# A change to a kernel

A Trainium2 kernel in raw Bass. Each change is traced through the code before it is run; then its result is given, and at the end why.

## The inputs

From the reference program:

~~~python
D_MODEL = 1024
BATCH = 1
SEQ = 512
DEPTH = 2
N_EVEN = (DEPTH + 1) // 2
N_ODD = DEPTH // 2
GDN_HEAD_DIM = 128
GDN_WIDTH = D_MODEL // 2
GDN_HEADS = GDN_WIDTH // GDN_HEAD_DIM
CONV_K = 4
CHUNK = 64
S5_WIDTH = D_MODEL - GDN_WIDTH
S5_GROUP = 16
S5_GROUPS = S5_WIDTH // S5_GROUP
S5_STATE = 64
SB_HEAD_DIM = 128
SB_HEADS = D_MODEL // SB_HEAD_DIM
QBLOCK = 128
FFN_HIDDEN = -(-8 * D_MODEL // (3 * 256)) * 256
EVEN_IN = 4 * GDN_WIDTH + 2 * GDN_HEADS + S5_WIDTH
NORM_EPS = 1e-6
kernel_name = "hybrid_gdn_s5_stickbreak_adaln"
~~~

The reference program's inputs, by name, type and shape:

~~~text
x: float32 [1, 512, 1024]
c: float32 [1, 1024]
ada_w: float32 [2, 1024, 6144]
ada_b: float32 [2, 6144]
norm_mix_w: float32 [2, 1024]
norm_ffn_w: float32 [2, 1024]
ffn_w_in: float32 [2, 1024, 5632]
ffn_w_out: float32 [2, 2816, 1024]
hy_w_in: float32 [1, 1024, 2568]
hy_conv_w: float32 [1, 4, 1536]
hy_a_log: float32 [1, 4]
hy_dt_bias: float32 [1, 4]
hy_head_norm_w: float32 [1, 128]
s5_lam_re: float32 [1, 32, 64]
s5_lam_im: float32 [1, 32, 64]
s5_log_dt: float32 [1, 32]
s5_b_re: float32 [1, 32, 64, 16]
s5_b_im: float32 [1, 32, 64, 16]
s5_c_re: float32 [1, 32, 16, 64]
s5_c_im: float32 [1, 32, 16, 64]
s5_d: float32 [1, 512]
s5_glu_w: float32 [1, 512, 512]
s5_glu_b: float32 [1, 512]
hy_w_out: float32 [1, 1024, 1024]
sb_w_in: float32 [1, 1024, 3072]
sb_w_out: float32 [1, 1024, 1024]
final_norm_w: float32 [1024]
~~~

## The kernel

This version passes the check below. Parts that the changes do not touch are left out, as marked.

~~~python
from contextlib import ExitStack
import numpy as np
import concourse.bass as bass
from concourse import mybir
F32 = mybir.dt.float32
F32R = mybir.dt.float32r
I32 = mybir.dt.int32
ALU = mybir.AluOpType
ACT = mybir.ActivationFunctionType
AX = mybir.AxisListType
P = 128
T = 512
# ... lines 13 to 42 left out
PI_1 = 6.28125
PI_2 = float(np.float32(0.0019350051879882812))
PI_3 = TWO_PI - PI_1 - PI_2
PI_BELOW = float(np.nextafter(np.float32(np.pi), np.float32(0)))
LN2_1, LN2_2 = 0.693359375, -2.12194440e-4
ROUND = 12582912.0
Z_OFF = (0, T, 2 * T, T + 384)
Z_BANK, Z_COL = tuple(o // T for o in Z_OFF), tuple(o % T for o in Z_OFF)
def trunk(nc, x, c, ada_w, ada_b, norm_mix_w, norm_ffn_w, ffn_w_in, ffn_w_out, hy_w_in, hy_conv_w,
          hy_a_log, hy_dt_bias, hy_head_norm_w, s5_lam_re, s5_lam_im, s5_log_dt, s5_b_re, s5_b_im,
          s5_c_re, s5_c_im, s5_d, s5_glu_w, s5_glu_b, hy_w_out, sb_w_in, sb_w_out, final_norm_w,
          out):
    ctx = ExitStack()
    with ctx:
        base = -(-nc.sbuf_base // 64) * 64
        def at(name, offset, shape, dt=F32):
            return nc.alloc_sbuf_tensor_at(name, shape, dt, offset=base + round(offset * KB))
        h = at("h", 0, [P, KT, T])
        raw = [at(f"raw{s}", 16 + 8 * s, [P, 2048]) for s in range(2)]
        whi = [at(f"whi{s}", 32 + 8 * s, [P, 2048], F32R) for s in range(2)]
        wlo = [at(f"wlo{s}", 48 + 8 * s, [P, 2048], F32R) for s in range(2)]
        hn_hi = at("hn_hi", 64, [P, KT, T], F32R)
        hn_lo = at("hn_lo", 80, [P, KT, T], F32R)
        gs_hi, gs_lo = at("gs_hi", 116, [P, KT, T], F32R), at("gs_lo", 162, [P, KT, T], F32R)
        ff_hi = at("ff_hi", 96, [P, 12, T], F32R)
        ff_lo = at("ff_lo", 120, [P, 12, T], F32R)
        ada1_in = [at(f"ada1_in{s}", 144 + 12 * s, [P, 3072]) for s in range(2)]
        ada1_acc = at("ada1_acc", 168, [P, 3072])
        qk_fold = at("qk_fold", 177.625, [P, 64])
        norm_fold = at("norm_fold", 180.5, [P, KT + 1, 16])
        x_tok = at("x_tok", 64, [P, TT, D])
        x_sq = at("x_sq", 154, [P, TT, D])
        x_n = at("x_n", 120, [P, KT, T])
        lam_raw = at("lam_raw", 182, [16, 4, P])
        ada_first = [at(f"ada_first{g}", o, [P, 4, D]) for g, o in enumerate((48, 96, 138, 80))]
        w_in = [at(f"w_in{n}", o, [P, PAIRS // 2, P]) for n, o in enumerate((104, 108, 138, 142))]
        b_re, b_im = (at(n, 112 + i, [P, PAIRS, GH]) for i, n in enumerate(("b_re", "b_im")))
        c_re, nc_re, nc_im = (at(n, 114 + i, [P, PAIRS, GH])
                              for i, n in enumerate(("c_re", "nc_re", "nc_im")))
        bb_re, bb_im = (at(n, 117 + i, [P, PAIRS, GH]) for i, n in enumerate(("bb_re", "bb_im")))
        w_ba = at("w_ba", 119, [P, KT, 8])
        w_ba_both = at("w_ba_both", 119.25, [P, KT, 16], F32R)
        w_ba_hi, w_ba_lo = w_ba_both[:, :, 0:8], w_ba_both[:, :, 8:16]
        u_perm = at("u_perm", 96, [P, 4, SC, NC])
        v_re = at("v_re", 120, [P, PAIRS, SC + 1, GH])
        v_im = at("v_im", 129, [P, PAIRS, SC + 1, GH])
        m_in = at("m_in", 138, [P, G, P])
        u_rows = at("u_rows", 154, [P, G, NC])
        m_pair, u_pair = (t[:, :, :].rearrange("p (i two) m -> p i two m", two=2) for t in (m_in, u_rows))
        wt_re = at("wt_re", 178, [P, PAIRS, SC, GH])
        wt_im = at("wt_im", 162, [P, PAIRS, SC, GH])
        s_re, s_im = at("s_re", 162, [P, PAIRS, NC]), at("s_im", 166, [P, PAIRS, NC])
        c_raw = at("c_raw", 170, [P, 2, 4, P])
        v_t = at("v_t", 186, [P, 6, SC + 1, GH])
        wt_t = at("wt_t", 186, [P, 1024])
        scan_a, scan_b = at("scan_a", 170, [P, 49 * PAIRS]), at("scan_b", 173.125, [P, 49 * PAIRS])
        pw_re, pw_im = (at(n, 176.25 + 0.5625 * i, [P, SC + 1, PAIRS])
                        for i, n in enumerate(("pw_re", "pw_im")))
        f_co = at("f_co", 177.375, [P, 2, PAIRS])
        scan_re = at("scan_re", 186, [P, PAIRS, 7, 7])
        y_s5 = at("y_s5", 162, [P, 4, SC, NC])
        ys_hi, ys_lo = at("ys_hi", 154, [P, 4, T], F32R), at("ys_lo", 182, [P, 4, T], F32R)
        ada0_in = [at(f"ada0_in{s}", 178 + 4 * s, [P, 1024]) for s in range(2)]
        ada0_acc = [at("ada0_acc0", 186, [P, 1024]), at("ada0_acc1", 194.5, [P, 1024])]
# ... lines 107 to 113 stand in the diff
            return at(name, offset, [P, NH, TT, P])
        cq, ck, cv = (conv[:, w_, :, :].rearrange("p h (c i) -> p h c i", c=TT) for w_ in range(3))
        dec, LT, k_tok, qdT = gdn("dec", 64), gdn("LT", 72), gdn("k_tok", 80), gdn("qdT", 88)
        attnT, rk_tok, kd_tok, v_tok = dec, k_tok, gdn("kd_tok", 96), cv
        def diagonal(name, offset):
            return at(name, offset, [P, NH, TT, 64])
        Da, DaT, Db, DbT, X = (diagonal(n, o) for n, o in (("Da", 108), ("DaT", 104), ("Db", 136),
                                                           ("DbT", 144), ("X", 60)))
        XT, Z = diagonal("XT", 108), diagonal("Z", 136)
        XTF, vn, wT = gdn("XTF", 120), gdn("vn", 104), gdn("wT", 144)
        o_n, o_z = gdn("o_n", 120), at("o_z", 128, [P, NH, T])
        mo_hi, mo_lo = at("mo_hi", 72, [P, NH, T], F32R), at("mo_lo", 80, [P, NH, T], F32R)
        sb_qk = at("sb_qk", 144, [P, 2, 4, T])
        sb_v = at("sb_v", 160, [P, TT, 4, P])
        zb = [at("zb0", 168, [P, 1280]), at("zb1", 136, [P, 1280])]
        e_b = at("e_b", 173, [P, 1280])
        sq_b = at("sq_b", 173, [P, T])
        e_7 = at("e_7", 152, [P, 1280])
        sp_hi, sp_lo = at("sp_hi", 178, [P, 1280], F32R), at("sp_lo", 183, [P, 1280], F32R)
        w_b = at("w_b", 112, [P, 1280])
        later = at("later", 141, [P, 640])
        later_hi, later_lo = at("later_hi", 194.5, [P, 640], F32R), at("later_lo", 197, [P, 640], F32R)
        ones_r, tril_r = at("ones_r", 117, [P, P], F32R), at("tril_r", 117.5, [P, P], F32R)
        ident_r, below_r = at("ident_r", 118, [P, P], F32R), at("below_r", 118.5, [P, P], F32R)
        out_tok = at("out_tok", 64, [P, TT, D])
        cursor = [190.0]
        def small(name, shape, dt=F32):
            t = at(name, cursor[0], shape, dt)
            cursor[0] += -(-int(np.prod(shape[1:])) // 8) * 8 * 4 / KB
            return t
        ident, ones, triu, tril, below = (small(n, [P, P])
                                          for n in ("ident", "ones", "triu", "tril", "below"))
        bd_lower = small("bd_lower", [P, P])
        level = [small(f"level{i}", [P, P]) for i in range(3)]
        tmp = [small(f"tmp{i}", [P, T]) for i in range(2)]
        S = at("S", 194.5, [P, NH, P])
        sq = small("sq", [P, T])
        skip = at("skip", 194.5, [GH, G, GH])
        sq_sum = small("sq_sum", [P, T])
        diag = small("diag", [P, TT, P])
        vec_a, vec_b = at("vec_a", 174.0, [96, P]), at("vec_b", 174.5, [93, P])
        ba_row = at("ba_row", 136, [16, T])
        vb = small("vb", [P, 93])
        ada_bias = small("ada_bias", [P, 96])
        mod = small("mod", [P, 96])
        c_col, c_act = small("c_col", [P, 8]), small("c_act", [P, 8])
        n_scale = small("n_scale", [P, KT])
        cst = small("cst", [P, 2])
        shift_bias = small("shift_bias", [P, 2])
        ss, rstd = small("ss", [P, TT]), small("rstd", [P, TT])
        ba = small("ba", [P, TT, 8])
        beta, g_log, gc, gc_exp, k_fac, s_fac = (small(n, [P, TT, NH]) for n in (
            "beta", "g_log", "gc", "gc_exp", "k_fac", "s_fac"))
        g_t = [at(f"g_t{i}", 177.5 + 0.0625 * i, [P, TT, NH]) for i in range(2)]
        neg_a, dt_b = small("neg_a", [P, NH]), small("dt_b", [P, NH])
        k_root, k_gain, k_minus, q_eps = (small(n, [P, NH, TT]) for n in (
            "k_root", "k_gain", "k_minus", "q_eps"))
        o_ss, o_rn = small("o_ss", [P, NH, TT]), small("o_rn", [P, NH, TT])
        bd_upper = small("bd_upper", [P, P])
        ba_fold = at("ba_fold", 119.75, [16, 8])
        fold_sum, mod_fold = small("fold_sum", [P, 32]), small("mod_fold", [P, 96])
        lam = at("lam", 184, [P, 12, PAIRS])
        q_pw = at("q_pw", 200.5, [P, 2, SC, PAIRS])
        g_tq = at("g_tq", 176.0, [P, 4, PAIRS])
# ... lines 178 to 206 left out
        vec_t, vec_ready, c_ready = sem("vectors_turned"), sem("vectors_ready"), sem("c_ready_then_mod_folded")
# ... lines 208 to 217 left out
        ada_used, mod_sum, mod_done = sem("ada_tiles_used"), sem("mod_summed"), sem("mod_ready")
# ... lines 219 to 299 left out
        def _(sp):
            def load_slot(n, s, views, first=False):
                if not first:
                    sp.wait_ge(lo_done, n - 1)
                for dst, src in views:
                    sp.dma_start(dst, src).then_inc(raw_in[s], 16)
# ... lines 306 to 312 left out
            def ada0_tile(part, t):
                n = 8 * (part - 2) + t
                if n >= 2:
                    sp.wait_ge(ada_used, n - 1)
                src = ada_w[0].rearrange("(p t) n -> p t n", t=8)[:, t, part * D:(part + 1) * D]
                sp.dma_start(ada0_in[n % 2][:, :], src).then_inc(ada0_ld[n % 2], 16)
            x_rows = x[0].rearrange("(t p) d -> p t d", p=P)
            for t in range(TT):
                sp.dma_start(x_tok[:, t, :], x_rows[:, t, :]).then_inc(x_in, 16)
            w = hy_w_in[0]
            U0 = 4 * W + 2 * NH
            for g in range(8):
                rows = ada_w[0].rearrange("(p t) n -> p t n", t=8)[:, 2 * (g % 4):2 * (g % 4) + 2, :]
                sp.dma_start(ada_first[g // 2][:, 2 * (g % 2):2 * (g % 2) + 2, :],
                             rows[:, :, (g // 4) * D:(g // 4 + 1) * D]).then_inc(first_ld[g], 16)
                if g == 3:
                    load_slot(0, 0, cols(w, U0)(0), first=True)
            load_slot(1, 1, cols(w, U0 + 256)(1), first=True)
            sp.wait_ge(rows_sum, 1)
            for par in range(2):
                rows = slice(64 * par, 64 * par + 64)
                for dst, src in ((b_re, s5_b_re), (b_im, s5_b_im)):
                    sp.dma_start(dst[rows, :, :], src[0].rearrange("(i two) p h -> two p i h", two=2)[par])\
                        .then_inc(bc_in, 16)
            for part, src in enumerate((s5_c_re, s5_c_im)):
                rows = src[0].rearrange("(q g) h p -> (g h) q p", q=4)
                for two in range(2):
                    sp.dma_start(c_raw[:, part, :, 64 * two:64 * two + 64], rows).then_inc(c_raw_in, 16)
            for s in range(2):
                load_slot(2 + s, s, cols(w, 256 * s)(s))
            sp.wait_ge(hn_done, KT)
            sp.dma_start(skip[:, :, :].rearrange("p g h -> p (g h)"), s5_d.to_broadcast([GH, W]))\
              .then_inc(skip_in, 16)
            for t in range(4):
                sp.wait_ge(block_free, B_U + t + 1)
                sp.dma_start(u_dram[:, t * P:(t + 1) * P, :].rearrange("j p c -> p j c"),
                             u_perm[:, t, :, :]).then_inc(u_out, 16)
            load_slot(4, 0, cols(w, 256 * 2)(0))
            sp.wait_ge(u_out, 64)
            for j in range(SC):
                sp.dma_start(u_rows[j * GH:(j + 1) * GH, :, :],
                             u_dram[j].rearrange("(g h) c -> h g c", h=GH)).then_inc(u_in, 16)
            for n in range(5, 8):
                load_slot(n, n % 2, cols(w, 256 * (n - 2))(n % 2))
            sp.wait_ge(v_done, 1)
            for t in range(8):
                ada0_tile(2, t)
                if t % 4 == 3:
                    load_slot(8 + t // 4, t // 4, cols(w, 256 * (6 + t // 4))(t // 4))
            for t in range(2):
                ada0_tile(3, t)
            sp.wait_ge(k_done, 8)
            sp.wait_ge(skip_done, 1)
            for j in range(1, SC):
                sp.dma_start(m_in[j * GH:(j + 1) * GH, :, j * GH:P],
                             m_in[0:GH, :, 0:P - j * GH]).then_inc(m_done, 16)
            for t in range(2, 4):
                ada0_tile(3, t)
            for s in range(2):
                load_slot(10 + s, s, cols(s5_glu_w[0], 256 * s, k=4)(s))
            for t in range(4, 8):
                ada0_tile(3, t)
            for t in range(2):
                ada0_tile(4, t)
            def scale_tile(t):
                if t >= 5:
                    sp.wait_ge(ada_used, 16 + t - 2)
                src = ada_w[0].rearrange("(p t) n -> p t n", t=8)[:, t, 4 * D:5 * D]
                sp.dma_start(scale_in[(t - 2) % 3][:, :], src).then_inc(first_ld[(t - 2) % 3], 16)
            sp.wait_ge(p_done, 8)
# ... lines 383 to 396 stand in the diff
                load_slot(12 + s, s, cols(hy_w_out[0], 256 * s)(s))
            for s in range(2):
                load_slot(14 + s, s, cols(hy_w_out[0], 512 + 256 * s)(s))
            sp.wait_ge(o_done, NH)
            for s in range(2):
                sp.dma_start(gate_in[s][:, :, :], ada_w[0].rearrange("(p t) n -> p t n", t=8)[
                    :, 4 * s:4 * s + 4, 5 * D:6 * D]).then_inc(gate_ld[s], 16)
            def ffn(layer, slot):
                first = 0
                for half, n_f in enumerate(HALVES):
                    def in_slots(i):
                        for s in range(2):
                            b = (slot + s) % 2
                            sp.wait_ge(lo_done, slot + 2 * i + s - 1)
                            dst = raw[b][:, :].rearrange("p (k two m) -> p k two m", k=KT, two=2)
                            for two in range(2):
                                src = ffn_w_in[layer][:, bass.ds(two * F + (first + s) * P + i * 256, P)]
                                sp.dma_start(dst[:, :, two, :], src.rearrange("(k p) m -> p k m", p=P))\
                                  .then_inc(raw_in[b], 16)
                    with sp.Fori(0, n_f // 2) as i:
                        in_slots(i)
                    slot += n_f
                    rows = ffn_w_out[layer][first * P:(first + n_f) * P, :]
                    with sp.Fori(0, 2) as i:
                        for s in range(4):
                            b = (slot + s) % 2
                            load_slot(slot + 4 * i + s, b, cols(rows, 512 * i + 128 * s, k=n_f, width=P)(b))
                    slot += 8
                    first += n_f
            ffn(0, 16)
            with sp.Fori(0, 2) as i:
                for pair in range(2):
                    for kind in range(3):
                        s = (3 * pair + kind) % 2
                        load_slot(54 + 6 * i + 3 * pair + kind, s,
                                  cols(sb_w_in[0], kind * D + 256 * pair + 512 * i)(s))
            early, late = sb_w_out[0][0:6 * P, :], sb_w_out[0][6 * P:8 * P, :]
            with sp.Fori(0, 2) as i:
                for s in range(2):
                    load_slot(66 + 2 * i + s, s, cols(early, 512 * i + 256 * s, k=6)(s))
            load_slot(70, 0, cols(late, 0, k=2, width=1024)(0))
            ffn(1, 71)
            for t in range(TT):
                if t < 3:
                    sp.wait_ge(tok_dve, t + 1)
                else:
                    sp.wait_ge(tok_act, 1)
                sp.dma_start(out[0].rearrange("(t p) d -> p t d", p=P)[:, t, :],
                             out_tok[:, t, :]).then_inc(out_sem, 16)
            sp.wait_ge(out_sem, 16 * TT)
        @block.tensor
        def _(pe):
            def pass3(o, lh, ll, rh, rl, first, last):
                pe.matmul(o, lh, rh, start=first, stop=False)
                pe.matmul(o, lh, rl, start=False, stop=False)
                return pe.matmul(o, ll, rh, start=False, stop=last)
            def gemm(b, s, j, rhs_hi, rhs_lo, k_tiles=KT, width=256, units=1, last_tile=None, between=None):
                mh = whi[s][:, 0:k_tiles * width].rearrange("p (k m) -> p k m", k=k_tiles)
                ml = wlo[s][:, 0:k_tiles * width].rearrange("p (k m) -> p k m", k=k_tiles)
                c0, c1 = j * P, (j + 1) * P
                for k in range(k_tiles):
                    if last_tile is not None and k == k_tiles - 1:
                        pe.wait_ge(block_free, last_tile)
                    last = pass3(bank[b][:, :], mh[:, k, c0:c1], ml[:, k, c0:c1],
                                 rhs_hi[:, k, :], rhs_lo[:, k, :], k == 0, k == k_tiles - 1)
# ... lines 462 to 542 left out
            def folded_parts(b, part, parts, fold):
                pe.wait_ge(c_ready, 1 + fold)
# ... lines 545 to 570 left out
            pe.wait_ge(c_ready, 1)
# ... lines 572 to 753 left out
                for o, rows, i, g in lanes(r):
                    pe.matmul(o[:, 0:wide * NC].rearrange("p (a c) -> p a c", c=NC)[:, :, 1:NC],
                              v_re[rows, i, 1:SC + 1, :], s_re[rows, i:i + wide, 0:NC - 1],
                              start=False, stop=False)
                for o, rows, i, g in lanes(r):
                    last = pe.matmul(o[:, 0:wide * NC].rearrange("p (a c) -> p a c", c=NC)[:, :, 1:NC],
                                     v_im[rows, i, 1:SC + 1, :], s_im[rows, i:i + wide, 0:NC - 1],
                                     start=False, stop=True)
                    if r == 7:
                        last.then_inc(p_sum, 1)
            for hd in range(NH):
                pe.wait_ge(dat_done, 2 * hd + 2)
                wait_drained(pe, "l", hd)
                mul_pair("d2", hd, DaT, Da)
                mul_pair("d2t", hd, Da, DaT)
            for hd in range(NH):
                wait_drained(pe, "d2t", hd)
                pe.wait_ge(x0_done, hd + 1)
                mul_pair("x1", hd, DbT, X)
            for hd in range(NH):
                wait_drained(pe, "d2", hd)
                mul_pair("d4", hd, DbT, Db)
                mul_pair("d4t", hd, Db, DbT)
            for hd in range(NH):
                wait_drained(pe, "d4t", hd)
                wait_drained(pe, "x1", hd)
                mul_pair("x2", hd, DaT, X)
            for hd in range(NH):
                wait_drained(pe, "d4", hd)
                mul_pair("d8t", hd, Da, DaT)
            for hd in range(NH):
                wait_drained(pe, "d8t", hd)
                wait_drained(pe, "x2", hd)
                mul_pair("x3", hd, DbT, X)
            for hd in range(NH):
                wait_drained(pe, "x3", hd)
                pair("xt", hd, block_of(X), eye_block)
            for lv in range(2):
                for hd in range(NH):
                    wait_drained(pe, "xt" if lv == 0 else "xc0", hd)
                    pair(f"z{lv}", hd, lt_block, block_of(X))
                if lv == 1:
                    pe.wait_ge(ys_done, 1)
                    four_blocks(10, B_GLU, ys_hi, ys_lo, k_tiles=4)
                for hd in range(NH):
                    wait_drained(pe, f"z{lv}", hd)
                    if lv > 0:
                        wait_drained(pe, "xtc0", hd)
                    mul_pair(f"xc{lv}", hd, XT, Z)
                for hd in range(NH):
                    mul_pair(f"xtc{lv}", hd, Z, XT)
            for hd in range(NH):
                wait_drained(pe, "xc1", hd)
                product("z2", hd, lambda o, c_: pe.matmul(
                    o[64:P, 0:64], LT[0:64, hd, c_, 64:P], X[0:64, hd, c_, :], start=True, stop=True))
            for hd in range(NH):
                wait_drained(pe, "z2", hd)
                wait_drained(pe, "xtc1", hd)
                product("xtc2", hd, lambda o, c_: pe.matmul(
                    o[0:64, 64:P], Z[64:P, hd, c_, :], XTF[64:P, hd, c_, 64:P], start=True, stop=True))
            pe.wait_ge(xt_zero, 1)
            for hd in range(NH):
                wait_drained(pe, "xtc2", hd)
                wait_drained(pe, "vt", hd)
# ... lines 818 to 824 stand in the diff
            for c_ in range(TT):
                for hd in range(NH):
                    if c_ == 0:
                        pe.wait_ge(qd_done, hd + 1)
                        wait_drained(pe, "at", hd)
                        wait_drained(pe, "u", hd)
                        wait_drained(pe, "w", hd)
                        pe.wait_ge(kd_done, hd + 1)
                        pe.wait_ge(block_free, B_OUT0)
                    else:
                        wait_drained(pe, f"s{c_ - 1}", hd)
                        product(f"ws{c_}", hd, lambda o, _: pe.matmul(
                            o, wT[:, hd, c_, :], S[:, hd, :], start=True, stop=True), n=1)
                        pe.matmul(bank[hd][:, c_ * P:(c_ + 1) * P], qdT[:, hd, c_, :], S[:, hd, :],
                                  start=True, stop=False)
                for hd in range(NH):
                    if c_ > 0:
                        wait_drained(pe, f"ws{c_}", hd)
                    last = pe.matmul(bank[hd][:, c_ * P:(c_ + 1) * P], attnT[:, hd, c_, :],
                                     vn[:, hd, c_, :], start=(c_ == 0), stop=True)
                    if c_ == TT - 1:
                        last.then_inc(o_done, 1)
                    else:
                        product(f"s{c_}", hd, lambda o, _: pe.matmul(
                            o, kd_tok[:, hd, c_, :], vn[:, hd, c_, :], start=True, stop=True), n=1)
            def mixed(r, ks):
                s, j = (r // 2) % 2, r % 2
                b = 4 + r if r < 4 else r - 4
                mh = whi[s][:, :].rearrange("p (k m) -> p k m", k=KT)
                ml = wlo[s][:, :].rearrange("p (k m) -> p k m", k=KT)
                for k in ks:
                    hi_, lo_ = (mo_hi, mo_lo) if k < 4 else (ys_hi, ys_lo)
                    last = pass3(bank[b][:, :], mh[:, k, j * P:(j + 1) * P], ml[:, k, j * P:(j + 1) * P],
                                 hi_[:, k % 4, :], lo_[:, k % 4, :], k == 4, k == 3)
                return last
            gdn_half, s5_half = (0, 1, 2, 3), (4, 5, 6, 7)
            pe.wait_ge(mix_s5, 4)
            slot_ready(12)
            for r in range(4):
                if r == 2:
                    for hd in range(NH):
                        pe.wait_ge(on_done, hd + 1)
                        for c_ in range(TT):
                            last = pe.transpose(bank[hd][:, c_ * P:(c_ + 1) * P], o_n[:, hd, c_, :], ident[:, :])
                        last.then_inc(o_turned, 1)
                    slot_ready(13)
                pe.wait_ge(drained[r], RING_USES[r])
                mixed(r, s5_half)
            pe.wait_ge(mo_done, NH)
            for r in range(4):
                mixed(r, gdn_half).then_inc(block_done, 1)
            for r in range(4, 8):
                if r % 2 == 0:
                    slot_ready(12 + r // 2)
                mixed(r, s5_half + gdn_half).then_inc(block_done, 1)
            def to_tokens(k):
                pe.wait_ge(h_scaled, 8 * 4 + k + 1)
                if k >= 2:
                    pe.wait_ge(fin_copied, k - 1)
                for t in range(TT):
                    last = pe.transpose(bank[4 + k % 2][:, t * P:(t + 1) * P],
                                        tmp[k % 2][:, t * P:(t + 1) * P], ident[:, :])
                last.then_inc(fin_t, 1)
            def gate_part(k):
# ... lines 889 to 1099 left out
        def _(act):
            count = [0]
            def step(ins):
                count[0] += 1
                ins.then_inc(act_step, 1)
                act.wait_ge(act_step, count[0])
# ... lines 1106 to 1137 left out
            act.activation(c_act[:, :], c_col[:, :], ACT.Silu).then_inc(c_ready, 1)
# ... lines 1139 to 1538 left out
        def _(dve):
            count = [0]
            def step(ins):
                count[0] += 1
                ins.then_inc(dve_step, 1)
                dve.wait_ge(dve_step, count[0])
# ... lines 1545 to 1577 left out
            def fold(acc, part=0, parts=1):
                for n in range(parts):
                    last = dve.tensor_reduce(mod_fold[:, 32 * (part + n):32 * (part + n) + 32],
                                             acc[:, n * D:(n + 1) * D].rearrange("p (j a) -> p j a", a=32),
                                             AX.X, ADD, apply_transpose=True)
                return last
# ... lines 1584 to 1591 left out
            def ada0_tile(part, t):
                n = 8 * (part - 2) + t
                acc = scale_acc if part == 4 else ada0_acc[part % 2]
# ... lines 1595 to 1600 left out
                if t == 0:
                    TS(acc[:, :], src, c_act[:, t:t + 1], None, MUL).then_inc(ada_used, 1)
                else:
                    dve.wait_ge(ada_used, n)
                    STT(acc[:, :], src, c_act[:, t:t + 1], acc[:, :], MUL, ADD)\
                        .then_inc(ada_used, 1)
# ... lines 1607 to 1619 left out
            def lo(n, s, width=2048):
                dve.wait_ge(hi_done, n + 1)
                TTO(wlo[s][:, 0:width], raw[s][:, 0:width], whi[s][:, 0:width].bitcast(F32), SUB)\
                    .then_inc(lo_done, 1)
# ... lines 1624 to 1662 left out
            def late_norm(n, shift, slot, unit, banks_of, scale):
                root_spread(n)
                lo(slot + 1, (slot + 1) % 2)
# ... lines 1666 to 1673 left out
                lo(slot + 2, slot % 2)
# ... lines 1675 to 1730 left out
            lo(0, 0)
# ... lines 1732 to 1751 left out
            lo(1, 1)
# ... lines 1753 to 1765 left out
            lo(2, 0)
            w_rows(1, 0)
            w_rows(1, 1)
            lo(3, 1)
# ... lines 1770 to 1786 left out
            def conv_block(i, r):
# ... lines 1788 to 1795 left out
                if r == 1:
                    lo(4 + 2 * i, 0)
                if r == 3:
                    lo(5 + 2 * i, 1)
# ... lines 1800 to 1845 left out
            dve.wait_ge(ada_used, 8)
            fold(ada0_acc[0])
# ... lines 1848 to 1861 left out
            conv_block(2, 3)
            fold_squares(1, (2, 3))
            dve.wait_ge(gc_sum, 1)
            step(dve.tensor_copy(gc[:, :, :], bank[7][:, 340:356].rearrange("p (c n) -> p c n", c=TT)))
            dve.tensor_copy(s_fac[:, :, :], bank[7][:, 356:372].rearrange("p (c n) -> p c n", c=TT))
            TTO(k_fac[:, :, :], bank[7][:, 356:372].rearrange("p (c n) -> p c n", c=TT), gc[:, :, :], SUB)\
                .then_inc(gc_diff, 1)
            for t in range(2, 4):
                ada0_tile(3, t)
            dve.wait_ge(qk_cols, 2)
            TS(q_eps[:, :, :].rearrange("p h c -> p (h c)"), bank[6][:, 0:16], EPS, P * EPS, ADD, MUL)\
                .then_inc(qk_cols, 1)
            step(TS(k_root[:, :, :].rearrange("p h c -> p (h c)"), bank[5][:, 0:16], EPS, None, ADD))
            step(dve.reciprocal(k_gain[:, :, :], k_root[:, :, :]))
            dve.wait_ge(g_ln, 2)
            step(TTO(k_gain[:, :, :], k_gain[:, :, :], beta[:, :, :].rearrange("p c h -> p h c"), MUL))
            TS(k_minus[:, :, :], k_gain[:, :, :], -1.0, None, MUL).then_inc(qk_cols, 1)
            dve.wait_ge(scan_done, 1)
            (xr7, xi7), (cr7, ci7) = carried(), carries()
            xr = s_re[:, :, :].rearrange("p i (b s) -> p i b s", s=8)[:, :, 1:8, 0:7]
            step(TTO(scan_re[:, :, :, :], xr7, cr7, MUL))
            step(TTO(xr, xr, scan_re[:, :, :, :], ADD))
            step(TTO(scan_re[:, :, :, :], xi7, ci7, MUL))
            TTO(xr, xr, scan_re[:, :, :, :], SUB).then_inc(scan_done, 1)
            def product(name, hd):
                q, b, _ = gp(name, hd)
                dve.wait_ge(gdn_done, q + 1)
                return bank[b].rearrange("p (c i) -> p c i", c=TT), drained[q % 4]
            dve.wait_ge(gates, 1)
            dve.wait_ge(qk_cols, 4)
            for hd in range(NH):
                src, _ = product("gr", hd)
                for c_ in range(TT):
                    last = TS(dec[:, hd, c_, :], src[:, c_, :], gc[:, c_, hd:hd + 1], 0.0, SUB, MIN)
                last.then_inc(dec_raw, 1)
            for hd in range(NH):
                src, free = product("kt", hd)
                dve.tensor_copy(k_tok[:, hd, :, :], src).then_inc(free, 1)
            for hd in range(NH):
                src, free = product("lt", hd)
                dve.wait_ge(dec_done, hd + 1)
                for c_ in range(TT):
                    last = STT(LT[:, hd, c_, :], src[:, c_, :], k_gain[:, hd, c_:c_ + 1], dec[:, hd, c_, :],
                               MUL, MUL)
                last.then_inc(free, 1)
            for hd in range(NH):
                src, free = product("at", hd)
                wait_drained(dve, "lt", hd)
                TTO(attnT[:, hd, :, :], src, dec[:, hd, :, :], MUL).then_inc(free, 1)
            def pair(name, hd):
                q, b, _ = gp(name, hd)
                dve.wait_ge(gdn_done, q + 1)
                return bank[b][:, 0:256].rearrange("p (c i) -> p c i", c=TT), drained[q % 4]
            def each(m_):
                return m_[:, 0:64].unsqueeze(1).to_broadcast([P, TT, 64])
            for hd in range(NH):
                src, free = pair("l", hd)
                TTO(Da[:, hd, :, :], src, each(strict_lower), MUL).then_inc(free, 1)
                wait_drained(dve, "l", hd)
                TTO(X[:, hd, :, :], each(eye), Da[:, hd, :, :], SUB).then_inc(x0_done, 1)
            for t in range(4, 6):
                ada0_tile(3, t)
            lo(10, 0, 1024)
            lo(11, 1, 1024)
# ... lines 1926 to 1932 stand in the diff
                wait_drained(dve, "gr", hd)
                TTO(qdT[:, hd, :, :], qdT[:, hd, :, :], cq[:, hd, :, :], MUL).then_inc(qd_done, 1)
            dve.wait_ge(scan_done, 3)
            dve.memset(sq_sum[:, :], 0.0).then_inc(sq_added, 8)
            def onto(name, dst, op):
                for hd in range(NH):
                    src, free = pair(name, hd)
                    TTO(dst[:, hd, :, :], dst[:, hd, :, :], src, op).then_inc(free, 1)
            def masked(lv):
                for hd in range(NH):
                    src, free = pair(f"z{lv}", hd)
                    TTO(Z[:, hd, :, :], src, each(level[lv]), MUL).then_inc(free, 1)
            onto("x1", X, ADD)
            for hd in range(NH):
                src, free = pair("d4t", hd)
                dve.tensor_copy(DaT[:, hd, :, :], src).then_inc(free, 1)
            onto("x2", X, ADD)
            onto("x3", X, ADD)
            masked(0)
            onto("xc0", X, SUB)
            onto("xtc0", XT, SUB)
            dve.wait_ge(ys_hi_done, 1)
            TTO(ys_lo[:, :, :], y_s5[:, :, :, :].rearrange("p k j c -> p k (j c)"),
                ys_hi[:, :, :].bitcast(F32), SUB).then_inc(ys_done, 1)
            masked(1)
            for r in range(4):
                dve.wait_ge(block_free, B_GLU + r + 1)
                TTO(y_s5[:, r, :, :], y_s5[:, r, :, :], tmp[r % 2][:, :].rearrange("p (j c) -> p j c", j=SC),
                    MUL).then_inc(glu_mul, 1)
            onto("xc1", X, SUB)
            for hd in range(NH):
                src, free = pair("xtc1", hd)
                TTO(XTF[0:64, hd, :, 0:64], XT[0:64, hd, :, :], src[0:64, :, :], SUB)
                TTO(XTF[64:P, hd, :, 64:P], XT[64:P, hd, :, :], src[64:P, :, :], SUB).then_inc(free, 1)
            for hd in range(NH):
                src, free = product("z2", hd)
                dve.tensor_copy(Z[64:P, hd, :, :], src[64:P, :, 0:64]).then_inc(free, 1)
# ... lines 1970 to 1979 stand in the diff
                    for hd in range(NH):
                        q, b, _ = gp(f"ws{c_}", hd)
                        dve.wait_ge(gdn_done, q + 1)
                        STT(vn[:, hd, c_, :], bank[b][:, 0:P], k_minus[:, hd, c_:c_ + 1], vn[:, hd, c_, :],
                            MUL, ADD).then_inc(drained[q % 4], 1)
                if c_ < TT - 1:
                    for hd in range(NH):
                        q, b, _ = gp(f"s{c_}", hd)
                        dve.wait_ge(gdn_done, q + 1)
                        if c_ == 0:
                            dve.tensor_copy(S[:, hd, :], bank[b][:, 0:P]).then_inc(drained[q % 4], 1)
                        else:
                            STT(S[:, hd, :], S[:, hd, :], s_fac[:, c_, hd:hd + 1], bank[b][:, 0:P], MUL, ADD)\
                                .then_inc(drained[q % 4], 1)
            for hd in range(NH):
                dve.wait_ge(o_sq_done, hd + 1)
                dve.tensor_reduce(o_ss[:, hd, :], tmp_o[hd % 2][:, :].rearrange("p (c i) -> p c i", c=TT),
                                  AX.X, ADD).then_inc(o_red, 1)
            dve.wait_ge(o_red, NH)
            STT(o_ss[:, :, :], o_ss[:, :, :], 1.0 / P, q_eps[:, :, :], MUL, ADD).then_inc(o_eps, 1)
            dve.wait_ge(o_root, 1)
            step(dve.reciprocal(o_rn[:, :, :], o_rn[:, :, :]))
            for hd in range(NH):
                TTO(o_n[:, hd, :, :], bank[hd].rearrange("p (c i) -> p c i", c=TT), bc(o_rn[:, hd, :], P), MUL)\
                    .then_inc(on_done, 1)
            for hd in range(NH):
                dve.wait_ge(o_turned, hd + 1)
                STT(o_z[:, hd, :], bank[hd], vb[:, HNW:HNW + 1], z_act[:, hd, :], MUL, MUL).then_inc(oz_done, 1)
            for hd in range(NH):
                dve.wait_ge(mo_hi_done, hd + 1)
                TTO(mo_lo[:, hd, :], o_z[:, hd, :], mo_hi[:, hd, :].bitcast(F32), SUB).then_inc(mo_done, 1)
            def residual(value, b, gate, m, units=1):
                dve.wait_ge(block_done, value)
                STT(h[:, m, :], bank[b], mod[:, bass.ds(gate + m, 1)], h[:, m, :], MUL, ADD)\
                    .then_inc(block_free, units)
            def residual_blocks(unit, slot, n, gate, banks_of):
                dve.wait_ge(lo_done, slot + 2)
                for m in range(KT):
                    residual(unit + m + 1, banks_of[m], gate, m)
                    if m % 2 and m < 5:
                        lo(slot + 2 + m // 2, (m // 2) % 2)
                    fold_square(n, m)
                    scaled_lo_of(n, m)
                    if m == 5:
                        shift_products(n, 24, slot + 4)
                        lo(slot + 2 + m // 2, (m // 2) % 2)
                    if m == 4:
                        for t in range(2):
                            ada0_tile(5, t)
            norm_scale(1, NFFN, 24)
            residual_blocks(B_OUT0, 12, 1, 16, (4, 5, 6, 7, 0, 1, 2, 3))
            late_norm(1, 24, 16, B_FF0, (0, 1), 1.0)
            def ffn(layer, slot, unit, n, gate):
                hidden = FT * layer
                for half, n_f in enumerate(HALVES):
                    if layer == 0:
                        if half == 1:
                            mod_parts(3, 6, 3)
                            step(dve.memset(ada1_acc[:, :], 0.0))
                    def hidden_tiles(i, ada_i=None, with_gate=False, first=False):
                        for s in range(2):
                            m = hidden + 2 * i + s
                            value = tmp[1]
                            if first and s == 0:
# ... lines 2044 to 2048 left out
                            else:
# ... lines 2050 to 2055 left out
                                lo(slot + 2 + 2 * i + s, (slot + s) % 2)
# ... lines 2057 to 2059 left out
                            if with_gate:
                                for t in range(2 + 3 * s, 5 + 3 * s):
                                    ada0_tile(5, t)
                                if s == 1:
                                    dve.wait_ge(ada_used, 32)
                                    fold(gate_acc).then_inc(c_ready, 1)
                            if ada_i is not None:
                                dve.wait_ge(ada1_ld[s], 64 * half + 16 * ada_i)
                                dve.wait_ge(ada_used, 30 + 8 * half + s + 2 * ada_i)
                                STT(ada1_acc[:, :], ada1_in[s][:, :], c_act[:, bass.ds(ada_i * 2 + (s - 2), 1)],
                                    ada1_acc[:, :], MUL, ADD).then_inc(ada_used, 1)
# ... lines 2071 to 2089 left out
                    if half == 0:
                        if layer == 0:
                            for s in range(4):
                                residual(unit + 2 * s + 2, s, gate, s, units=2)
                                lo(slot + 2 + s, (slot + s) % 2, n_f * P if s < 2 else 2048)
                                if s == 0:
                                    dve.wait_ge(ada_used, 40)
                                    fold(ada1_acc, parts=3).then_inc(c_ready, 1)
                        with dve.Fori(1 - layer, 2) as i:
                            for s in range(4):
                                residual(unit + 8 * i + 2 * s + 2, s, gate, 4 * i + s, units=2)
                                lo(slot + 2 + s + 4 * i, (slot + s) % 2, n_f * P if s < 2 else 2048)
                    else:
                        if not final:
                            norm_scale(n + 1, NMIX + 8, 48)
                        for m in range(KT):
# ... lines 2106 to 2112 left out
                            if m == 6 and not final:
                                lo(slot + 2 + m, (slot + m) % 2)
# ... lines 2115 to 2117 left out
                            if m < 6:
                                lo(slot + 2 + m, (slot + m) % 2, n_f * P)
                            if m == 0 and not final:
                                dve.wait_ge(ada_used, 48)
                                fold(ada1_acc, parts=3).then_inc(c_ready, 1)
# ... lines 2123 to 2166 left out
            def next_lo(p_, kind):
                if p_ < 4:
                    n = 56 + 3 * p_ + kind
                    lo(n, n % 2)
# ... lines 2171 to 2203 left out
            lo(68, 0, 1536)
            first_heads(3)
            lo(69, 1, 1536)
# ... lines 2207 to 2210 left out
            lo(70, 0)
            out_lo(7)
            for m in range(KT):
# ... lines 2214 to 2222 left out
                if m == 0:
                    dve.wait_ge(pair_steps, RAW_71_READ)
                    lo(71, 1)
# ... lines 2226 to 2238 left out
        def _(pool):
            count = [0]
            def step(ins):
                count[0] += 1
                ins.then_inc(pool_step, 1)
                pool.wait_ge(pool_step, count[0])
# ... lines 2245 to 2360 left out
            pool.wait_ge(ada_used, 18)
            for t in range(2, KT):
                pool.wait_ge(first_ld[(t - 2) % 3], 16 * (2 + (t - 2) // 3))
                step(pool.tensor_scalar(scale_part[:, :], scale_in[(t - 2) % 3][:, :], c_act[:, t:t + 1], None, MUL))
                pool.tensor_tensor(scale_acc[:, :], scale_acc[:, :], scale_part[:, :], ADD).then_inc(ada_used, 1)
                pool.wait_ge(ada_used, 17 + t)
# ... lines 2367 to 2373 left out
            pool.wait_ge(ada_used, 32)
            for half in range(2):
                with pool.Fori(1, 5) as i:
                    for s in range(2):
                        pool.wait_ge(ada_used, 29 + 8 * half + s + 2 * i)
# ... lines 2379 to 2414 left out
~~~

## The check

Each version is built for the chip and then run in the instruction-level simulator with its race detector on. The run must end, and the outputs must be finite and agree with the reference within bounds. A version can fail by a data race, a semaphore race, a deadlock, NaN or inf, wrong values, a read of memory that it has not written, or a refusal by the build. The simulator fills memory that was never written with NaN and refuses most reads of bytes that still belong to an earlier tile.

## Change 1, to the kernel above

~~~diff
--- before.py
+++ after.py
@@ -107,7 +107,7 @@
         gate_in = [at(f"gate_in{s}", o, [P, 4, D]) for s, o in enumerate((96, 138))]
         gate_acc = at("gate_acc", 112, [P, 1024])
         scale_in = [at(f"scale_in{s}", o, [P, 1024]) for s, o in enumerate((132, 140, 178))]
-        scale_acc, scale_part = at("scale_acc", 52, [P, 1024]), at("scale_part", 128, [P, 1024])
+        scale_acc, scale_part = ada0_acc[1], at("scale_part", 128, [P, 1024])
         conv = at("conv", 96, [P, 3, NH, T])
         z_act = at("z_act", 170, [P, NH, T])
         def gdn(name, offset):
@@ -383,14 +383,12 @@
             for i in range(SC):
                 sp.dma_start(y_dram[i].rearrange("(g h) c -> h g c", h=GH),
                              u_rows[i * GH:(i + 1) * GH, :, :]).then_inc(y_out, 16)
-            sp.wait_ge(ada_used, 18)
-            for t in range(2, 5):
-                scale_tile(t)
             sp.wait_ge(y_out, 128)
             for t in range(4):
                 sp.dma_start(y_s5[:, t, :, :],
                              y_dram[:, t * P:(t + 1) * P, :].rearrange("i p c -> p i c")).then_inc(y_in, 16)
-            for t in range(5, 8):
+            sp.wait_ge(ada_used, 18)
+            for t in range(2, 8):
                 scale_tile(t)
             sp.wait_ge(gdn_done, GDN_AT[("z1", NH - 1)] + 1)
             for s in range(2):
@@ -818,7 +816,7 @@
                 mul("u", hd, XTF, v_tok)
                 pe.wait_ge(rk_done, hd + 1)
                 mul("w", hd, rk_tok, XTF)
-                if hd == 0:
+                if hd == 1:
                     pe.wait_ge(block_free, B_GLU + 1)
                     folded_parts(0, 2, 3, 1)
             pe.wait_ge(mod_done, 2)
@@ -1926,7 +1924,7 @@
             for t in range(6, 8):
                 ada0_tile(3, t)
             dve.wait_ge(ada_used, 16)
-            fold(ada0_acc[1], 1)
+            step(fold(ada0_acc[1], 1))
             for t in range(2):
                 ada0_tile(4, t)
             for hd in range(NH):
@@ -1970,10 +1968,9 @@
             for hd in range(NH):
                 src, free = product("xtc2", hd)
                 TS(XTF[0:64, hd, :, 64:P], src[0:64, :, 64:P], -1.0, None, MUL).then_inc(free, 1)
+            lo(12, 0)
             dve.wait_ge(ada_used, 24)
             fold(scale_acc, 2).then_inc(c_ready, 1)
-            dve.wait_ge(c_ready, 2)
-            lo(12, 0)
             mod_parts(1, 2, 3)
             for c_ in range(TT):
                 if c_ > 0:
~~~

### Trace

1. The diff, in order.
 - `scale_acc` moves from offset 52 to the alias `ada0_acc[1]`, offset 194.5, 4 KiB.
 - SP: loads of scale tiles 2 to 4 move behind the `y_out` wait and the `y_s5` loads, together with `wait_ge(ada_used, 18)`.
 - PE: `folded_parts(0, 2, 3, 1)` on bank 0 moves from head 0 to head 1 of the u/w loop.
 - DVE: the fold of `ada0_acc[1]` gets `step`.
 - DVE: `lo(12, 0)` goes before the wait on `ada_used` 24 and the fold; `dve.wait_ge(c_ready, 2)` disappears.

2. Does tile 0 of part 4 overwrite the accumulator before part 3 is folded? `ada0_tile(3, t)` uses `ada0_acc[3 % 2]`, the same bytes. `dve.wait_ge(ada_used, 16)` covers its last write. `step(fold(ada0_acc[1], 1))` takes the returned `tensor_reduce` and waits for its `dve_step`. Only then does `ada0_tile(4, 0)` write with TS. The added `step` closes this overlap.

3. What else lies at 194.5 to 198.5? The `small` cursor starts at 190.0. A [P, P] float32 takes 512 bytes, 0.5 KiB. `ident, ones, triu, tril, below` end at 192.5, `bd_lower` at 193.0, the three `level` tiles at 194.5. Each `tmp` is [P, 512], 2 KiB: `tmp[0]` is 194.5 to 196.5 and `tmp[1]` 196.5 to 198.5. `S` is 194.5 to 196.5. So the new `scale_acc` coincides exactly with both `tmp` tiles.

4. When is `scale_acc` live? DVE writes it at t = 0 and updates it at t = 1, taking `ada_used` to 18. Pool waits for 18, and for t = 2 to 7 runs `pool.tensor_tensor(scale_acc, scale_acc, scale_part, ADD)`, taking `ada_used` from 19 to 24. DVE folds at `dve.wait_ge(ada_used, 24)`, after the xtc2 drains.

5. Is `tmp` used inside that window? Between the tile-4 writes and the fold DVE runs, for r = 0 to 3, `dve.wait_ge(block_free, B_GLU + r + 1)` and `TTO(y_s5[:, r], y_s5[:, r], tmp[r % 2], MUL)`. r = 0 reads `tmp[0]`, r = 1 `tmp[1]`, r = 2 and 3 each again. The values must be GLU gates. PE makes the GLU blocks with `four_blocks(10, B_GLU, ys_hi, ys_lo, k_tiles=4)` only after `pe.wait_ge(ys_done, 1)`, and `ys_done` comes from DVE's `ys_lo`, issued after `ada0_tile(4, 1)`. The producer of `tmp` is in left-out lines, but a gate derived from these banks can only be written after that point, hence over the live partial sum.

6. Does a wait hold Pool away from those gates? Its printed loop waits for `ada_used` 18, `first_ld` at 32 or 48, and `ada_used` 17 + t. SP issues tiles 2 to 7 after the `y_s5` loads, before any printed wait on GLU. No term in these waits refers to `block_free` or `glu_mul`. In the other direction, the printed chain to the GLU blocks is `ys_hi_done`, `ys_done`, then `block_free`, none of which implies `ada_used` 24. Pool's read-modify-write and the gate write, as well as DVE's read of `tmp[r % 2]`, touch the same bytes without an order. With the former offset 52 they were separate memory.

7. Could it at least come out right by timing? No: if Pool ended all six sums first, the gate writes would still destroy the result before the fold, which follows the GLU loop in DVE program order. If Pool ran later, it would add onto gates. Either way the modulation columns of part 4 are wrong.

8. Is `S` also a danger? Its first write is DVE's copy for `s0`, after `mod_parts(1, 2, 3)`. PE's `pe.wait_ge(mod_done, 2)` stands before the recurrence, and `folded_parts` waits for `c_ready` 2. The fold is therefore done before `s0` exists.

9. Does `lo(12, 0)` before the fold block anything? It waits for `hi_done` 13. PE now needs `c_ready` 2 at head 1, which follows `lo(12, 0)` on DVE. Whether ACT places the twelfth high part behind drains of later u/w heads is left out; this cycle stays undecided. The bytes of `wlo[0]` at 48 to 56 no longer contain the accumulator, so the removed wait is not needed for them.

10. Weighing. The hang of step 9 is only possible, and would come after the GLU. The overlap of steps 3 to 7 exists on every schedule and is met first, during Pool's accumulation. The race detector should report unordered accesses between Pool's accumulator and the gate tiles; without it, the values would be wrong.

Verdict before the run: it fails with a data race (chance of passing: 4 in 100).

### Result

The version read memory that it had not written, or went out of bounds.

~~~text
RuntimeError: Attempt to read data for sbuf tensor ada0_acc1_112 (id: 69) accessed memory that's potentially conflicting with
  - tmp0_168 (line 59, 
~~~

## Trying a fix

Steps 3 to 7 found it: `ada0_acc1_112` (id 69) is the aliased accumulator, `tmp0_168` the gate tile on its bytes; the message is cut after `line 59`. One repair is separate bytes: 148 to 152, dead after `p_done` 8 and before head 2's `wT`.

~~~diff
--- before.py
+++ after.py
@@ -108,5 +108,5 @@
         gate_acc = at("gate_acc", 112, [P, 1024])
         scale_in = [at(f"scale_in{s}", o, [P, 1024]) for s, o in enumerate((132, 140, 178))]
-        scale_acc, scale_part = ada0_acc[1], at("scale_part", 128, [P, 1024])
+        scale_acc, scale_part = at("scale_acc", 148, [P, 1024]), at("scale_part", 128, [P, 1024])
         conv = at("conv", 96, [P, 3, NH, T])
         z_act = at("z_act", 170, [P, NH, T])
@@ -1926,6 +1926,4 @@
             dve.wait_ge(ada_used, 16)
             step(fold(ada0_acc[1], 1))
-            for t in range(2):
-                ada0_tile(4, t)
             for hd in range(NH):
                 wait_drained(dve, "gr", hd)
@@ -1933,4 +1931,7 @@
             dve.wait_ge(scan_done, 3)
             dve.memset(sq_sum[:, :], 0.0).then_inc(sq_added, 8)
+            dve.wait_ge(p_done, 8)
+            for t in range(2):
+                ada0_tile(4, t)
             def onto(name, dst, op):
                 for hd in range(NH):
~~~

`m_in` ends its use before `p_done` 8, and `DbT` stops at 148. PE waits for `c_ready` 2 at head 1, so the fold precedes head 2's `wT` at 148. The early `lo(12, 0)` misses the accumulator. Remaining risks are a left-out user of 148 to 152, a drain order that makes the new `p_done` wait circular, and step 9's possible cycle through `hi_done` 13. The last weighs most. Chance of passing: 66 in 100.

The patched version passed the check.

The pass confirms that separate bytes cure the read fault while `lo(12, 0)` stays early. That 148 to 152 is free from `p_done` 8 on was a guess at left-out lines; this run fits it. The patch gives up summing part 4's first two tiles before `p_done` 8, and needs the new wait for `m_in`'s bytes. The `step` on part 3's fold is no longer needed against tile 0 of part 4, which now writes other bytes; dropping it is untested. The patched version was not run on a chip.

## Why change 1 failed

The deciding rule is the check's: most reads of bytes that still belong to another tile are refused. The overlap itself comes from the code's offsets. The lines that write `tmp` are left out: that the gates are what was written there is inferred from DVE's printed read of `tmp[r % 2]` and from the name in the message. Before the change, the accumulator at 52 shared nothing with the gates, and the wait for `c_ready` 2 kept `lo(12, 0)` off it.

By the code's addresses a chip would be harmed as well: gates would replace or mix with the partial sum. This was not run.

The trace in hindsight. Steps 3 to 7 reached the real overlap, and their sizes and counts hold. The wrong turn is step 10: "The race detector should report unordered accesses between Pool's accumulator and the gate tiles". It assumed without checking that the detector speaks before the ownership check.

Step 7 had already shown that no timing avoids a read of foreign bytes. So an ownership fault should have been weighed beside the data race as the verdict. Step 10 also says that the overlap is met "during Pool's accumulation"; by step 7 it may instead be met only at the gate writes, if Pool ends first.

Step 9's possible cycle, from `lo(12, 0)` waiting for `hi_done` 13 before the fold, was left undecided. The patched version keeps that order and PE's wait at head 1, and it ran to the end, so the cycle does not arise there. (Its "twelfth high part" is that of slot 12, the thirteenth, as `hi_done` 13 says.)

To carry over. When an accumulator is aliased onto another buffer, add up every name on those bytes, `small` allocations included, over its whole life. If another name is written before the last read, this check can report a foreign-tile read rather than a race.
